# A change to a kernel

A Trainium2 kernel in raw Bass. Each change is traced through the code before it is run; then its result is given, and at the end why.

## The inputs

From the reference program:

~~~python
D_MODEL = 1024
BATCH = 1
SEQ = 512
DEPTH = 2
DEC_BATCH = 8
DEC_SEQ = 4
PAST_LEN = 4096
PAGE_SIZE = 128
N_MIXERS = 2
N_GLA = (DEPTH + 1) // 2
N_HGRN = DEPTH // 2
CHUNK = 64
GLA_HEADS = 4
GLA_KEY_DIM = D_MODEL // 2
GLA_VAL_DIM = D_MODEL
GLA_DK = GLA_KEY_DIM // GLA_HEADS
GLA_DV = GLA_VAL_DIM // GLA_HEADS
GLA_GATE_RANK = 16
GLA_GATE_NORM = 16.0
HGRN_EXPAND = 128
HGRN_HEADS = D_MODEL // HGRN_EXPAND
HGRN_F_DIM = D_MODEL
HGRN_I_DIM = D_MODEL
HGRN_DF = HGRN_F_DIM // HGRN_HEADS
HGRN_DI = HGRN_I_DIM // HGRN_HEADS
D_FF = 2816
PLE_DIM = 256
RMS_EPS = 1e-6
kernel_name = 'hybrid_gla_hgrn2_macaron_step'
_drawn_inputs = setup_inputs
def setup_inputs(seed: int = 0) -> dict:
    key = jax.random.key(seed)
    ks = iter(jax.random.split(key, 40))
    nrm = lambda shape, scale: jax.random.normal(next(ks), shape, jnp.float32) * scale
    gain = lambda shape: 1.0 + nrm(shape, 0.02)
    D = D_MODEL
    gla_in_w = 2 * GLA_KEY_DIM + 2 * GLA_VAL_DIM + GLA_GATE_RANK
    hgrn_in_w = 2 * HGRN_F_DIM + 2 * HGRN_I_DIM
    return {
        'x_prompt': nrm((BATCH, SEQ, D), 1.0),
        'x_sample': nrm((DEC_BATCH, DEC_SEQ, D), 1.0),
        'state_gla': nrm((N_GLA, DEC_BATCH, GLA_HEADS, GLA_DK, GLA_DV), 0.5),
        'state_hgrn': nrm((N_HGRN, DEC_BATCH, HGRN_HEADS, HGRN_DF, HGRN_DI), 0.5),
        'p_prompt': nrm((DEPTH, BATCH, SEQ, PLE_DIM), 1.0),
        'p_sample': nrm((DEPTH, DEC_BATCH, DEC_SEQ, PLE_DIM), 1.0),
        'ffn1_norm': gain((DEPTH, D)),
        'ffn1_w_gu': nrm((DEPTH, D, 2 * D_FF), D ** -0.5),
        'ffn1_w_down': nrm((DEPTH, D_FF, D), D_FF ** -0.5),
        'mix_norm': gain((DEPTH, D)),
        'gla_w_in': nrm((N_GLA, D, gla_in_w), D ** -0.5),
        'gla_w_gk_up': nrm((N_GLA, GLA_GATE_RANK, GLA_KEY_DIM), GLA_GATE_RANK ** -0.5),
        'gla_b_gk': nrm((N_GLA, GLA_KEY_DIM), 0.1),
        'gla_gn': gain((N_GLA, GLA_DV)),
        'gla_w_out': nrm((N_GLA, GLA_VAL_DIM, D), GLA_VAL_DIM ** -0.5),
        'hgrn_w_in': nrm((N_HGRN, D, hgrn_in_w), D ** -0.5),
        'hgrn_gn': gain((N_HGRN, HGRN_DI)),
        'hgrn_w_out': nrm((N_HGRN, HGRN_I_DIM, D), HGRN_I_DIM ** -0.5),
        'hgrn_lower_bounds': nrm((DEPTH, HGRN_F_DIM), 0.1),
        'ffn2_norm': gain((DEPTH, D)),
        'ffn2_w_gu': nrm((DEPTH, D, 2 * D_FF), D ** -0.5),
        'ffn2_w_down': nrm((DEPTH, D_FF, D), D_FF ** -0.5),
        'ple_norm': gain((DEPTH, D)),
        'ple_w_gate': nrm((DEPTH, D, D), D ** -0.5),
        'ple_w_proj': nrm((DEPTH, PLE_DIM, D), PLE_DIM ** -0.5),
        'final_norm': gain((D,)),
    }
def setup_inputs(seed=0):
    import zlib
    import numpy as np
    out = dict(_drawn_inputs(seed))
    spreads = {}
    factors = {'ffn1_norm': 3.729,
     'gla_gn': 15.034,
     'hgrn_gn': 57.296,
     'ffn2_norm': 6.566,
     'ple_norm': 64.0,
     'final_norm': 7.773}
    for name, (base, spread) in spreads.items():
        noise = np.random.default_rng([zlib.crc32(name.encode()), seed]).standard_normal(out[name].shape)
        drawn = base * np.exp(spread * noise) if base else spread * noise
        out[name] = __import__('jax').numpy.asarray(drawn.astype(out[name].dtype))
    for name, factor in factors.items():
        out[name] = (out[name] * factor).astype(out[name].dtype)
    return out
~~~

## The kernel

This version passes the check below. Parts that the changes do not touch are left out, as marked.

~~~python
from contextlib import ExitStack
import concourse.bass as bass
from concourse import mybir
ALU = mybir.AluOpType
ACT = mybir.ActivationFunctionType
F32 = mybir.dt.float32
F32R = mybir.dt.float32r
U32 = mybir.dt.uint32
P = 128
D = 1024
KT_D = D // P
T_PROMPT = 512
N_SEQ, T_SEQ = 8, 4
T_SAMPLE = N_SEQ * T_SEQ
T = T_PROMPT + T_SAMPLE
HALF = T // 2
# ... lines 17 to 22 left out
ROW_GN = 9 * KT_D
# ... lines 24 to 39 left out
LASTTILE = T - P
SROW = P - T_SAMPLE
# ... lines 42 to 64 left out
        self.gi = gi
        self.gla = gi < 2
# ... lines 67 to 103 left out
V_BANKS = [0, 1, 2, 3, 7]
# ... lines 105 to 108 left out
def _build(nc, a, o, ctx):
    def sb(name, shape, dt=F32, where=ctx):
        return where.enter_context(nc.sbuf_tensor(name, shape, dt))
    ps = ctx.enter_context(nc.psum_tensor("ps", [P, 8, 512], F32))
# ... lines 113 to 120 left out
    ones = sb("ones", [P, P])
# ... lines 122 to 128 left out
    rstd = sb("rstd", [P, T])
    rstdT = sb("rstd_tok", [P, 5])
    ssq = sb("ssq", [P, T])
    tG = sb("t_gate", [P, T])
    tU = sb("t_up", [P, T])
    DEC = sb("decay_chunk", [P, 4, NCH])
    DECS = sb("decay_seq", [P, 4, N_SEQ])
# ... lines 136 to 155 left out
        PT = sb("p_feat", [P, 2, T], F32, region)
# ... lines 157 to 160 left out
    with ExitStack() as region:
        Q = sb("q", [P, 4 * T], F32, region)
        K = sb("k", [P, 4 * T], F32, region)
        G = sb("gate_sum", [P, 4 * T], F32, region)
        V = sb("v_tok", [P, 5, VCOLS], F32, region)
        AT = sb("attn", [P, 16, P], F32, region)
        ATS = sb("attn_s", [P, 4, T_SAMPLE], F32, region)
# ... lines 168 to 172 left out
    with ExitStack() as region:
        for nm, w in (("al_q", 4 * T), ("al_k", 4 * T), ("al_g", 4 * T), ("al_v", 5 * VCOLS), ("al_at", 16 * P),
                      ("al_ats", 4 * T_SAMPLE), ("al_og", KT_D * T)):
# ... lines 176 to 179 left out
        ST = sb("states", [P, 4, VCOLS], F32, region)
    with ExitStack() as region:
        for nm, w in (("al3_q", 4 * T), ("al3_k", 4 * T), ("al3_g", 4 * T), ("al3_v", 5 * VCOLS), ("al3_at", 16 * P),
                      ("al3_ats", 4 * T_SAMPLE)):
# ... lines 184 to 196 left out
    ROWS = rstd[0:VROWS, 0:P]
# ... lines 198 to 200 left out
    gn = vecs[:, ROW_GN:ROW_GN + 3]
    bgk = vecs[:, ROW_BGK:ROW_BGK + 4]
    lbr = vecs[:, ROW_LB:VROWS].rearrange("p (l m) -> p l m", m=KT_D)
    names = (
        "raw0 raw1 raw2 raw3 hi_made lo_made mm_units pc masks_made const_dma x_in w_gkup_in p_in s0_in out_y "
        "out_state dve_const pool_const ident_made x_turned h_done uh_done sq_done u_done ssq_added norm_mm "
        "b11_made diff_u diff_hi diff_lo sums_made sum_hi sum_lo prod_mm part_copied prod_out down_scaled "
        "ln_done rstd_done tg_done up_evicted silu_done hid_mul hid_hi hid_done feat_out v_out lb_a lb_b lb_c "
        "lb_done gk_mm x_out x_made gate_abs gate_exp gate_ln ls_made c_made kx_made gd_made gd_abs gd_exp "
        "gd_ln k_made gate_made q_made kt_zero wup_zero k0_made diff_made ek_made eq_made kt_made qt_made lvl_mm lvl_out "
# ... lines 211 to 217 stand in the diff
    def pair(b):
        return ps[:, b:b + 2, 0:HALF]
    def halves(ap):
        return ap.rearrange("p (a b) -> p a b", a=2)
# ... lines 222 to 234 left out
    KTS = tU[:, 0:P]
    QTS = tU[:, P:2 * P].rearrange("p (i t) -> p i t", i=2)
    SQ = G[:, 2 * T:2 * T + 1024].rearrange("p (i n) -> p i n", i=2)
    O2 = K[:, :].rearrange("p (j t) -> p j t", j=4)
# ... lines 239 to 244 left out
    def odd_chunks(ap, step=1):
        return view(ap, P if step == 1 else 2 * P - 1, [(2 * P, 2), (step, P)])
    def chunk_of(t, x):
        return t[:, x * P:(x + 1) * P]
    def prompt_of(t, h):
        return t[:, h * T_PROMPT:(h + 1) * T_PROMPT]
    def sample_of(t, gr, h):
        t0 = gr.NH * T_PROMPT + h * T_SAMPLE
        return t[:, t0:t0 + T_SAMPLE]
    def samples(t, gr):
        return t[:, gr.NH * T_PROMPT:gr.NH * T]
# ... lines 256 to 270 left out
    DK, EQ = EX[:, 0:2 * T], EX[:, 2 * T:4 * T]
    def p_sample_col(kt):
        return HALF + 32 + kt * T_SAMPLE
    T3, T2, T1, T4 = range(4)
    S3, S1, S2, S4 = range(4)
    P7 = ssq[:, 0:HALF]
# ... lines 277 to 283 left out
        return 16 * (n // RING + 1 + (NK // 2) * sum(n >= START["ffn", f] + UP_UNITS for f in range(4)))
    def half_slot(w, base, h, n=1):
        return w[:, (base + h // 2) % RING, (h % 2) * 512:(h % 2) * 512 + n * 512]
    def nth(F, per, k, i):
        return per * (NK * F + k) + i
# ... lines 289 to 294 stand in the diff
        def load_unit(base, i, j, src, nkt, width):
            n = base + j
            slot = n % RING
            if n >= RING:
# ... lines 299 to 301 left out
        def cols(w, k0, k1, c0, n):
            v = w.rearrange("(k p) n -> p k n", p=P)
            return v[:, k0:k1, bass.ds(c0, n)]
        def ffn(F):
            l, base = F // 2, START["ffn", F]
            gu, dn = w_gu[F % 2][l], w_dn[F % 2][l]
            for j in range(UP_UNITS):
                load_unit(base, 0, j, cols(gu, 0, KT_D, (j // 2) * P + (j % 2) * F_FF, P), KT_D, P)
            for k in range(NK):
# ... lines 311 to 315 left out
                for slot, c0 in ((g, 0), (u, F_FF)):
                    sp.dma_start(RAW[:, slot, :].rearrange("p (k n) -> p k n", k=KT_D), cols(gu, 0, KT_D, c0 + (k + PLAIN) * P, P))\
                      .then_inc(raw_sem[slot], 16)
            for m in range(KT_D):
                for u, (k0, k1) in enumerate(DOWN_KT):
                    if m == 0 and u in (0, 2):
                        sp.wait_ge(s["sums_made"], nth(F, 3, NK - 2 + u // 2, 3))
                    load_unit(base + UP_UNITS, 0, m * 3 + u, cols(dn, k0, k1, m * P, P), k1 - k0, P)
        def token_loads():
            sp.dma_start(XIN[:, 0:4, :], a["x_prompt"][0].rearrange("(c p) d -> p c d", p=P)).then_inc(s["x_in"], 16)
            sp.dma_start(XIN[0:T_SAMPLE, 4, :], a["x_sample"].rearrange("b t d -> (b t) d")).then_inc(s["x_in"], 16)
        def state_loads(gr):
            st = a["state_gla"] if gr.gla else a["state_hgrn"]
# ... lines 329 to 372 left out
        def ple(l):
            n = START["ple", l]
            for i, m in enumerate(PLE_ORDER):
# ... lines 376 to 380 left out
                if i == 3:
                    sp.wait_ge(s["h_done"], 8 * (4 * l + 3) + 8)
                    sp.dma_start(PIN[:, 0:4, :], a["p_prompt"][l, 0].rearrange("(c p) d -> p c d", p=P)).then_inc(s["p_in"], 16)
                    sp.dma_start(PIN[0:T_SAMPLE, 4, :], a["p_sample"][l].rearrange("b t d -> (b t) d")).then_inc(s["p_in"], 16)
# ... lines 385 to 391 left out
        for c in range(5):
            sp.wait_ge(s["y_out_a" if c % 2 else "y_out_v"], c // 2 + 1)
            if c < 4:
                sp.dma_start(o["y_p"][0, c * P:(c + 1) * P, :], YT[:, c, :]).then_inc(s["out_y"], 16)
            else:
                sp.dma_start(o["y_s"].rearrange("b t d -> (b t) d"), YT[0:T_SAMPLE, 4, :]).then_inc(s["out_y"], 16)
# ... lines 398 to 400 left out
    def _(pe):
# ... lines 402 to 406 left out
        def products(slot, nk, k0, kt_total, bank, xh, xl, m0=0, kw=P, before=None, w0=0, cut=HALF, read=None):
# ... lines 408 to 423 left out
        def norm(e, by_token=False):
            pe.wait_ge(s["ssq_added"], 8 * e + 8)
# ... lines 426 to 428 left out
            if by_token:
                for c in range(5):
                    t0 = c * P if c < 4 else LASTTILE
                    mm = pe.matmul(ps[:, 4, 300 + c:301 + c], ssq[:, t0:t0 + P], ones[:, 0:1], start=True, stop=True)
            mm.then_inc(s["norm_mm"], 1)
        def ffn(F):
# ... lines 435 to 454 left out
            def product(h, xh, xl, bank, start):
                for k in range(KH):
                    for part, (w, x) in enumerate(((WH, xh), (WH, xl), (WL, xh))):
                        mm = pe.matmul(ps[:, bank, 0:HALF], half_slot(w, base, h)[:, k * P:(k + 1) * P], x(k),
                                       start=start and k == 0 and part == 0, stop=k == KH - 1 and part == 2,
                                       skip_group_check=True)
# ... lines 461 to 508 left out
        def feature_tile(gr, j, n):
# ... lines 510 to 538 left out
            products(n % RING, KT_D, 0, KT_D, b, UH, UL,
                     before=wait_u(e) if j == 0 and gr.g == 0 else None,
                     cut=T_PROMPT // 2 if gr.has_r <= j < gr.nfeat else HALF).then_inc(s["mm_units"], 1)
# ... lines 542 to 565 left out
        def values(gr, u, n):
            unit_ready(n)
            for c in range(5):
                t0 = c * P if c < 4 else LASTTILE
# ... lines 570 to 638 left out
        def mix(gr):
# ... lines 640 to 685 left out
            def inter(j):
                h = j // gr.vt_per_head
                for c in range(1, NCH):
                    mm = pe.matmul(ps[:, 4 + j, c * P:(c + 1) * P], ST[:, c - 1, j * P:(j + 1) * P],
                                   chunk_of(Q, h * NCH + c), start=False, stop=(c == NCH - 1), skip_group_check=True)
# ... lines 691 to 695 left out
            for j in range(4):
                h = j // gr.vt_per_head
                pe.matmul(ps[:, 1, j * 32:(j + 1) * 32], V[0:T_SAMPLE, 4, j * P:(j + 1) * P], ATS[0:T_SAMPLE, h, :],
                          start=(j == 0), stop=False, skip_group_check=True)
            pe.wait_ge(s["sq_out"], gi + 1)
            for j in range(4):
                for i in range(2):
                    mm = pe.matmul(ps[:, 1, j * 32:(j + 1) * 32], SQ[:, i, j * P:(j + 1) * P], SEL[:, i, :],
                                   start=False, stop=(j == 3 and i == 1), skip_group_check=True)
            mm.then_inc(s["os_mm"], 1)
            inter(2)
# ... lines 707 to 718 stand in the diff
            if part == 0:
                pe.wait_ge(s["kmask_made"], 2 * gi + 2)
                pe.wait_ge(s["var_ln"], 2 * gi + 1)
            else:
# ... lines 723 to 769 left out
        def ple(l):
            n = START["ple", l]
            e = 4 * l + 3
            for i, m in enumerate(PLE_ORDER):
                unit_ready(n + i)
                if m is not None:
                    if m == 0:
                        pe.wait_ge(s["h_done"], 8 * e + 6)
                    elif 2 <= m < 6:
                        pe.wait_ge(s["p_out"], 8 * l + m + 3)
                    elif m >= 6:
                        pe.wait_ge(s["ple_t"], 8 * l + m - 3)
                    products((n + i) % RING, KT_D, 0, KT_D, 2 * (m % 4), UH, UL, before=wait_u(e) if m == 0 else None,
                             read=s["u_free"] if l == 0 and m == KT_D - 1 else None).then_inc(s["mm_units"], 1)
                if m == 0:
# ... lines 785 to 792 left out
                    mm.then_inc(s["p_turned"], 1)
                if m is None:
                    for j in range(4 * (i - 2), 4 * (i - 2) + 4):
                        if j == 0:
                            pe.wait_ge(s["p_lo"], 2 * l + 2)
# ... lines 798 to 800 left out
                        elif j >= 4:
                            pe.wait_ge(s["p_out"], 8 * l + j - 3)
                        mm = products((n + i) % RING, 2, 0, 2, 2 * ((j + 2) % 4), PH, PL, m0=(j % 4) * P, kw=512)
                        mm.then_inc(s["mm_units" if j % 4 == 3 else "ple_mm"], 1)
        def turn(src, m, bank):
            for c in range(4):
                turn_chunk(psf[:, bank * 512 + c * P:bank * 512 + (c + 1) * P], src[:, c, m * P:(m + 1) * P], c)
            return pe.transpose(psf[:, bank * 512 + 4 * P:bank * 512 + 4 * P + T_SAMPLE],
                                src[0:T_SAMPLE, 4, m * P:(m + 1) * P], ident[0:T_SAMPLE, 0:T_SAMPLE])
# ... lines 810 to 831 left out
        def turn_out(c, m):
            cols = P if c < 4 else T_SAMPLE
            pe.wait_ge(s["y_made"], m + 1)
            return pe.transpose(psf[0:cols, (2 * (c % 4)) * 512 + m * P:(2 * (c % 4)) * 512 + (m + 1) * P],
                                YF[:, m, c * P:c * P + cols], ident[:, :])
        for m in range(KT_D):
            for c in range(3):
# ... lines 839 to 850 stand in the diff
                pe.wait_ge(s["ln_done"], N_LN)
            else:
                pe.wait_ge(s["y_out_v"], 1)
            for m in range(KT_D):
                mm = turn_out(c, m)
            mm.then_inc(s["y_turned"], 1)
    @block.scalar
    def _(act):
# ... lines 859 to 868 left out
        def square_out(e, m):
            act.wait_ge(s["h_done"], 8 * e + m + 1)
            act.wait_ge(s["ssq_added"], 8 * e + m - 1)
            act.activation((tG, tU)[m % 2][:, :], H[:, m, :], ACT.Square).then_inc(s["sq_done"], 1)
        def scaled_out(m):
            act.activation(YF[:, m, :], H[:, m, :], ACT.Copy, scale=gain_of(8, m)).then_inc(s["y_even"], 1)
            act.wait_ge(s["y_even"], m + 1)
            act.activation(odd_chunks(YF[:, m, :]), odd_chunks(H[:, m, :], -1), ACT.Copy, scale=gain_of(8, m))\
               .then_inc(s["y_made"], 1)
        def high_out(e, m):
            act.activation(UH[:, m, :], H[:, m, :], ACT.Copy, scale=gain_of(e, m)).then_inc(s["uh_done"], 1)
        def tile_out(e, m, mc):
            act.wait_ge(s["h_done"], m + (8 * e + 1))
            if not isinstance(m, int) or 8 * e + m >= 2:
                act.wait_ge(s["ssq_added"], m + (8 * e - 1))
# ... lines 884 to 888 left out
            act.activation((tG, tU)[mc % 2][:, :], flat_of(H, m), ACT.Square).then_inc(s["sq_done"], 1)
# ... lines 890 to 892 left out
        def norm(e, by_token=False):
# ... lines 894 to 897 left out
            act.activation(halves(rstd[:, :]), pair(4), ACT.Ln, bias=consts[:, 0:1], scale=1.0 / D).then_inc(s["ln_done"], 1)
# ... lines 899 to 902 left out
            act.activation(rstd[:, :], rstd[:, :], ACT.Exp, scale=-0.5).then_inc(s["rstd_done"], 1)
        def ffn(F):
# ... lines 905 to 935 left out
            def part_copy(k, i):
                b = 4 * (k % 2) + i
                act.wait_ge(s["prod_mm"], prod_no(F, k, ("P1", "P6")[i]))
                if k >= 2:
                    act.wait_ge(s["prod_out"], nth(F, 4, k - 2, 4))
                act.activation(ps[:, b + 1, 0:HALF], ps[:, b, 0:HALF], ACT.Copy).then_inc(s["part_copied"], 1)
# ... lines 942 to 946 left out
            def up_out(f):
# ... lines 948 to 951 left out
                act.activation(halves(tU[:, :]), pair(4 * f + 2), ACT.Copy, scale=-1.0).then_inc(s["up_evicted"], 1)
# ... lines 953 to 971 left out
            for i, (t, sign) in enumerate(((T1, -1.0), (T2, -1.0), (T3, 1.0), (T4, -1.0))):
                act.wait_ge(s["diff_u"], 16 * F + 4 * i + 4)
                act.activation(TD[:, t, 0, :], TDF[:, t, 1, :], ACT.Copy, scale=sign).then_inc(s["diff_hi"], 1)
            high_rows(0)
            up_out(0)
            silu(0)
            high_sum2(0)
# ... lines 979 to 988 stand in the diff
                part_copy(k, 1)
                if k + 1 < NK:
                    high_rows(k + 1)
                else:
# ... lines 993 to 1017 left out
        def features(gr):
            n = gr.start
            for j in range(gr.nfeat):
# ... lines 1021 to 1023 left out
                if not gr.gla and j == 4:
                    gate(gr)
                if not gr.gla and j == 6:
# ... lines 1027 to 1055 left out
        def queries(gr, h0, h1):
            act.wait_ge(s["feat_out"], gr.feat0 + 4 + h1)
            parts = [Q[:, h0 * T_PROMPT:h1 * T_PROMPT], Q[:, 4 * T_PROMPT + h0 * T_SAMPLE:4 * T_PROMPT + h1 * T_SAMPLE]]
            for q in parts:
                ins = act.activation(q, q, ACT.Silu)
            ins.then_inc(s["q_made"], 1)
        def values_out(gr, tiles):
            act.wait_ge(s["mm_units"], gr.v_unit + 4)
            act.wait_ge(s["rstd_done"], gr.norm + 1)
            for c in tiles:
                if c < 4:
                    ins = act.activation(V[:, c, :], ps[:, V_BANKS[c], :], ACT.Copy, scale=rstdT[:, c:c + 1])
                else:
                    for j in range(REP):
                        ins = act.activation(V[32 * j:32 * j + 32, c, :], ps[SROW:P, V_BANKS[c], :], ACT.Copy,
                                             scale=rstdT[SROW:P, c:c + 1])
                ins.then_inc(s["v_out"], 1)
        def level_queries(gr, l):
# ... lines 1074 to 1082 left out
            for r in range(2):
                ins = act.activation(compact(EQ, gr, L, r), query_half(G, gr, L, r), ACT.Exp, scale=gs)
            ins.then_inc(s["eq_made"], 1)
            if l == 0:
# ... lines 1087 to 1090 left out
                for r in range(2):
                    ins = act.activation(two_chunks(KTb[:, 0, :], gr, L, r), key_half(K, gr, L, r), ACT.Copy)
                ins.then_inc(s["k0_made"], 1)
# ... lines 1094 to 1098 left out
        def level_out(gr, l):
# ... lines 1100 to 1104 left out
            for r in range(2):
                for i in range(64 // L):
                    rows = slice(2 * L * i + L * r, 2 * L * i + L * r + L)
                    ins = act.activation(view(AT[rows], (P if r else L) + 2 * L * i, [(2 * P, 2 * NH), (1, L)]),
                                         view(psf[rows], 512 * b0 + 64 * r + L * i, [(P, 2 * NH), (1, L)]), ACT.Copy)
            ins.then_inc(s["lvl_out"], 1)
# ... lines 1111 to 1142 left out
        def mix(gr):
# ... lines 1144 to 1158 left out
                act.activation(KD[:, 8 * part:8 * part + 8, :].rearrange("p x k -> p (x k)"), psf[:, 0:8 * P], ACT.Copy)\
                   .then_inc(s["kd_out"], 1)
            act.wait_ge(s["feat_out"], gr.feat0 + gr.nfeat + 4)
            act.activation(OG[:, 4 * gr.g:4 * gr.g + 4, :], OG[:, 4 * gr.g:4 * gr.g + 4, :], ACT.Silu).then_inc(s["og_silu"], 1)
# ... lines 1163 to 1172 stand in the diff
            act.wait_ge(s["seqmask_made"], 2)
            for i in range(2):
                act.activation(KM(i)[:, 0:NH * P], ps[:, 0, 0:NH * P], ACT.Copy, scale=seqmask[:, i, 0:1])\
                   .then_inc(s["kmask_made"], 1)
# ... lines 1177 to 1183 left out
            act.activation(ORS[:, 0:NH, 0:T_PROMPT], ps[:, 4:4 + NH, :], ACT.Ln, bias=consts[:, 0:1], scale=1.0 / gr.V)\
               .then_inc(s["var_ln"], 1)
            act.activation(ORS[:, 0:NH, T_PROMPT:T], ps[:, 1, P:P + NH * T_SAMPLE].rearrange("p (h t) -> p h t", h=NH),
# ... lines 1187 to 1190 left out
        def out_high(l):
            for j in range(4):
                if j == 0:
                    act.wait_ge(s["og_pre"], 10 * l + 10)
# ... lines 1195 to 1202 left out
        def ple(l):
            e, n = 4 * l + 3, START["ple", l]
            def next_high(tiles):
                for k in tiles:
                    act.wait_ge(s["u_free"], k + 1)
                    high_out(e + 1, k)
            for i, m in enumerate(PLE_ORDER):
# ... lines 1210 to 1212 left out
                if m == 0:
                    norm(e)
                    for kt in range(2):
                        act.wait_ge(s["p_feat"], 2 * (2 * l + kt + 1))
                        act.activation(PH[:, kt, :], PT[:, kt, :], ACT.Copy).then_inc(s["p_hi"], 1)
# ... lines 1218 to 1277 left out
        act.activation(rstdT[0:T_SAMPLE, 4:5], rstdT[0:T_SAMPLE, 4:5], ACT.Exp, scale=-0.5).then_inc(s["rstd_done"], 1)
        act.wait_ge(s["rstd_done"], 10)
        for c in (1, 3):
            act.wait_ge(s["y_turned"], c + 1)
            act.activation(YT[:, c, :], psf[:, 1024 * c:1024 * c + D], ACT.Copy, scale=rstdT[:, c:c + 1]).then_inc(s["y_out_a"], 1)
    @block.vector
    def _(dve):
# ... lines 1285 to 1300 left out
        def ffn(F):
            base, e = START["ffn", F], 2 * F
            t1, t2 = slice(0, HALF), slice(HALF, T)
            def gate_out(f):
# ... lines 1305 to 1308 left out
                dve.tensor_tensor(halves(tG[:, :]), pair(4 * f), halves(rstd[:, :]), ALU.mult).then_inc(s["tg_done"], 1)
            def diffs():
                def td(t, i):
                    return TDF[:, t, 1, i * HALF:(i + 1) * HALF]
                for i in range(KH):
                    dve.wait_ge(s["b11_made"], 4 * F + i + 1)
                    dve.scalar_tensor_tensor(out=td(T1, i), in0=H[:, i, t2], scalar=gains[:, gain_row(e), i:i + 1],
                                             in1=SUM[:, i, 0:HALF], op0=ALU.mult, op1=ALU.subtract).then_inc(s["diff_u"], 1)
                for i in range(KH):
                    dve.wait_ge(s["diff_u"], 16 * F + i + 1)
                    dve.scalar_tensor_tensor(out=td(T2, i), in0=H[:, KH + i, t2], scalar=gains[:, gain_row(e), KH + i:KH + i + 1],
                                             in1=td(T1, i), op0=ALU.mult, op1=ALU.subtract).then_inc(s["diff_u"], 1)
# ... lines 1321 to 1323 left out
                for i in range(KH):
                    dve.scalar_tensor_tensor(out=td(T4, i), in0=H[:, KH + i, t1], scalar=gains[:, gain_row(e), KH + i:KH + i + 1],
                                             in1=td(T2, i), op0=ALU.mult, op1=ALU.subtract).then_inc(s["diff_u"], 1)
# ... lines 1327 to 1333 left out
            def sums(k):
# ... lines 1335 to 1346 left out
            def sum2(k):
# ... lines 1348 to 1351 left out
                dve.tensor_tensor(SUM[:, S2, :], SUM[:, S1, :], RAW[:, g, 0:512], ALU.add).then_inc(s["sums_made"], 1)
            def sum4(k):
# ... lines 1354 to 1357 left out
                dve.tensor_tensor(SUM[:, S4, :], SUM[:, S2, :], RAW[:, g, 512:1024], ALU.add).then_inc(s["sums_made"], 1)
# ... lines 1359 to 1366 left out
            def out11(k):
                dve.wait_ge(s["hid_mul"], NF * F + PLAIN + k)
                dve.wait_ge(s["prod_mm"], prod_no(F, k, "P2"))
                dve.tensor_tensor(tG[:, t1], ps[:, 4 * (k % 2), 0:HALF], rstd[:, t1], ALU.mult).then_inc(s["prod_out"], 1)
            def out22(k):
# ... lines 1372 to 1374 left out
                dve.tensor_tensor(tU[:, t2], ps[:, b + 1, 0:HALF], P7, ALU.add).then_inc(s["prod_out"], 1)
            def out21(k):
                b = 4 * (k % 2)
                dve.wait_ge(s["prod_mm"], prod_no(F, k, "P4"))
                dve.tensor_tensor(tU[:, t1], ps[:, b + 2, 0:HALF], P7, ALU.add).then_inc(s["prod_out"], 1)
            def out12(k):
                dve.wait_ge(s["prod_mm"], prod_no(F, k, "P3"))
                dve.tensor_tensor(tG[:, t2], ps[:, 4 * (k % 2) + 1, 0:HALF], rstd[:, t2], ALU.mult).then_inc(s["prod_out"], 1)
            def last_hidden():
# ... lines 1384 to 1386 left out
                dve.tensor_tensor(HID[:, NF - 1, :], tG[:, :], tU[:, :], ALU.mult).then_inc(s["hid_mul"], 1)
# ... lines 1388 to 1446 left out
        def feature_out(gr, j, n, dst, scale=None):
# ... lines 1448 to 1452 left out
            else:
                dve.scalar_tensor_tensor(out=halves(dst), in0=src, scalar=scale, in1=halves(rstd[:, :]),
                                         op0=ALU.mult, op1=ALU.mult).then_inc(s["feat_out"], 1)
        def head_out(gr, j, n, t, h, scale):
# ... lines 1457 to 1459 left out
            for dst, src, r in ((prompt_of(t, h).rearrange("p (a n) -> p a n", a=2), ps[:, b:b + 2, 0:2 * P], halves(rstd[:, 0:T_PROMPT])),
                                (sample_of(t, gr, h), ps[:, b + 1, 2 * P:2 * P + T_SAMPLE], rstd[:, T_PROMPT:T])):
                if scale is None:
                    ins = dve.tensor_tensor(dst, src, r, ALU.mult)
                else:
                    ins = dve.scalar_tensor_tensor(out=dst, in0=src, scalar=scale, in1=r, op0=ALU.mult, op1=ALU.mult)
            ins.then_inc(s["feat_out"], 1)
# ... lines 1467 to 1474 left out
        def features(gr):
# ... lines 1476 to 1479 left out
            if gr.gi == 1:
                dve.wait_ge(s["x_out"], 4)
                dve.tensor_copy(halves(G[:, 0:2 * T_PROMPT]), OG[:, 6:8, 0:T_PROMPT])
                dve.tensor_copy(halves(samples(G, gr)), OG[:, 6:8, T_PROMPT:T]).then_inc(s["x_made"], 1)
# ... lines 1484 to 1542 left out
        def diagonal(gr):
            dve.wait_ge(s["diag_mm"], gr.gi + 1)
            X = gr.NH * NCH
            dve.tensor_tensor(AT[:, 0:X, :], psf[:, 2048:2048 + X * P].rearrange("p (x n) -> p x n", x=X),
                              ident[:, :].rearrange("p (o n) -> p o n", o=1).to_broadcast([P, X, P]),
                              ALU.mult).then_inc(s["diag_out"], 1)
        def level_out(gr, l):
# ... lines 1550 to 1553 left out
            if l == 0:
                S = T_SAMPLE
                dve.tensor_tensor(ATS[0:S, 0:NH, :], ps[0:S, 6, 0:NH * 32].rearrange("p (x n) -> p x n", x=NH),
                                  ident[0:S, 0:S].rearrange("p (o n) -> p o n", o=1).to_broadcast([S, NH, S]),
                                  ALU.mult).then_inc(s["sdiag_out"], 1)
# ... lines 1559 to 1565 left out
            for r in range(2):
                ins = dve.copy_predicated(query_half(AT, gr, L, r), view(masks[:, l, r, :].bitcast(U32), 0, msk),
                                          compact(psf[:, 512 * b0:512 * b0 + 1024], gr, L, r))
            ins.then_inc(s["lvl_out"], 1)
            if l < 2:
                S = T_SAMPLE
                dst = ATS[0:S, 0:NH, :].rearrange("p x (n l) -> p x n l", l=2 * L)[:, :, :, L:2 * L]
# ... lines 1573 to 1575 left out
                dve.copy_predicated(dst, msk, data).then_inc(s["slvl_out"], 1)
        def level_diffs(gr, l):
# ... lines 1578 to 1584 left out
            for r in range(2):
                ins = dve.tensor_tensor(compact(DK, gr, L, r), last_key(G, gr, L, r), key_half(G, gr, L, r), ALU.subtract)
            ins.then_inc(s["diff_made"], 1)
        def level_gates(gr, l):
# ... lines 1589 to 1593 left out
            for r in range(2):
                g2 = query_half(G, gr, L, r)
                ins = dve.tensor_tensor(g2, g2, last_key(G, gr, L, r), ALU.add)
            ins.then_inc(s["gate_made"], 1)
        def level_keys(gr, l):
# ... lines 1599 to 1608 left out
            for r in range(2):
                ins = dve.tensor_tensor(two_chunks(KTb[:, l % 2, :], gr, L, r), key_half(K, gr, L, r),
                                        compact(DK, gr, L, r), ALU.mult)
            ins.then_inc(s["kt_made"], 1)
# ... lines 1613 to 1628 left out
        def gate(gr):
            k = gr.gi - 1
            dve.wait_ge(s["ls_made"], k)
            for h in range(4):
                for g in head_parts(G, gr, h):
                    ins = dve.tensor_scalar(g, g, L1M[:, gr.h0 + h:gr.h0 + h + 1], None, ALU.add)
            ins.then_inc(s["c_made"], 1)
# ... lines 1636 to 1638 left out
        def gate_diff(gr):
            dve.wait_ge(s["c_made"], gr.gi - 1)
            for h in range(4):
                for x, g in zip(head_parts(GX, gr, h), head_parts(G, gr, h)):
                    ins = dve.tensor_scalar(x, g, LLB[:, gr.h0 + h:gr.h0 + h + 1], None, ALU.subtract)
            ins.then_inc(s["gd_made"], 1)
        def gate_end(gr):
# ... lines 1646 to 1648 left out
            for h in range(4):
                for g, x in zip(head_parts(G, gr, h), head_parts(GX, gr, h)):
                    ins = dve.scalar_tensor_tensor(out=g, in0=g, scalar=LLB[:, gr.h0 + h:gr.h0 + h + 1], in1=x,
                                                   op0=ALU.max, op1=ALU.add)
            ins.then_inc(s["gate_made"], 1)
        def mix(gr):
            gi, NH = gr.gi, gr.NH
            if gr.gla:
# ... lines 1657 to 1665 left out
            if gr.gla:
# ... lines 1667 to 1671 left out
            dve.tensor_tensor(K[:, 0:NH * T], K[:, 0:NH * T], EX[:, 0:NH * T], ALU.mult).then_inc(s["kdec_made"], 1)
            dve.wait_ge(s["kdec_made"], gi + 1)
            dve.tensor_copy(KR[:, 0:NH], samples(K, gr).rearrange("p (h o t) -> p h o t", h=NH, o=1)
                            .to_broadcast([P, NH, REP, T_SAMPLE])).then_inc(s["ks_made"], 1)
            dve.wait_ge(s["chunk_exp"], gi + 1)
            dve.tensor_tensor(Q[:, 0:NH * T], Q[:, 0:NH * T], EP[:, 0:NH * T], ALU.mult)\
# ... lines 1678 to 1683 left out
            for c in range(1, NCH):
                dve.wait_ge(s["u_mm"], 4 * gi + c + 1)
                dve.wait_ge(s["s_made"], 4 * gi + c)
                for h in range(NH):
                    hv = slice(h * gr.V, (h + 1) * gr.V)
                    ins = dve.scalar_tensor_tensor(out=ST[:, c, hv], in0=ST[:, c - 1, hv], scalar=DEC[:, h, c:c + 1],
# ... lines 1690 to 1719 stand in the diff
            dve.wait_ge(s["us_mm"], 3 * gr.gi + part + 1)
            for b in SEQ_PARTS[part]:
                for h in range(gr.NH):
                    hv = slice(h * gr.V, (h + 1) * gr.V)
                    ins = dve.scalar_tensor_tensor(out=S0[:, b, hv], in0=S0[:, b, hv], scalar=DECS[:, h, b:b + 1],
                                                   in1=ps[:, US_BANKS[b % 3], hv], op0=ALU.mult, op1=ALU.add)
                ins.then_inc(s["snew_made"], 1)
# ... lines 1727 to 1730 left out
        def out_proj(l):
# ... lines 1732 to 1735 left out
            for m in range(KT_D):
# ... lines 1737 to 1740 left out
                dve.tensor_tensor(tile_of(H, m), pair(OUT_BANKS[m]), tile_of(H, m), ALU.add).then_inc(s["h_done"], 1)
# ... lines 1742 to 1744 left out
        def ple(l):
            e, n = 4 * l + 3, START["ple", l]
            def residual(m):
                dve.wait_ge(s["ple_sig"], 8 * l + m + 1)
                dve.tensor_tensor(GT[:, m, :], PX[:, m, :], GT[:, m, :], ALU.mult).then_inc(s["ple_x"], 1)
                dve.wait_ge(s["ple_x"], 8 * l + m + 1)
                dve.tensor_tensor(H[:, m, :], H[:, m, :], GT[:, m, :], ALU.add).then_inc(s["h_done"], 1)
            for i, m in enumerate(PLE_ORDER):
# ... lines 1753 to 1755 left out
                if m == 0:
                    dve.wait_ge(s["p_turned"], l + 1)
                    for kt in range(2):
                        dve.tensor_copy(PT[:, kt, 0:T_PROMPT], ps[:, 6 + kt, :]).then_inc(s["p_feat"], 1)
                        dve.tensor_copy(PT[:, kt, T_PROMPT:T], ps[:, 1, p_sample_col(kt):p_sample_col(kt) + T_SAMPLE])\
                           .then_inc(s["p_feat"], 1)
                if m is not None:
# ... lines 1763 to 1773 left out
                    dve.tensor_tensor(halves(GT[:, m, :]), pair(2 * (m % 4)), halves(rstd[:, :]), ALU.mult).then_inc(s["ple_t"], 1)
                    if m == 0:
                        for kt in range(2):
                            dve.wait_ge(s["p_hi"], 2 * l + kt + 1)
                            dve.tensor_tensor(PL[:, kt, :], PT[:, kt, :], PH[:, kt, :].bitcast(F32), ALU.subtract).then_inc(s["p_lo"], 1)
                    continue
                for j in range(4 * (i - 2), 4 * (i - 2) + 4):
                    if j % 4 == 3:
                        dve.wait_ge(s["mm_units"], n + i + 1)
                    else:
                        dve.wait_ge(s["ple_mm"], 6 * l + 3 * (j // 4) + j % 4 + 1)
                    dve.tensor_copy(halves(PX[:, j, :]), pair(2 * ((j + 2) % 4))).then_inc(s["p_out"], 1)
# ... lines 1786 to 1793 left out
        dve.memset(ones[:, :], 1.0).then_inc(s["dve_const"], 1)
# ... lines 1795 to 1810 left out
        dve.tensor_tensor(seqmask[:, :, 0:2], seqmask[:, :, 0:2], seqmask[:, :, 2:4], ALU.add).then_inc(s["seqmask_made"], 1)
        dve.wait_ge(s["seqmask_made"], 1)
        dve.tensor_tensor(seqmask[:, :, 0:1], seqmask[:, :, 0:1], seqmask[:, :, 1:2], ALU.add).then_inc(s["seqmask_made"], 1)
        dve.wait_ge(s["lb_a"], 1)
        dve.tensor_scalar(lbd[:, 4, :], lbd[:, 0, :], -1.0, None, ALU.mult).then_inc(s["lb_a"], 1)
# ... lines 1816 to 1823 left out
        for l in range(2):
            ffn(2 * l)
            if l == 1:
                bounds()
            for g in range(2):
                features(GROUPS[2 * l + g])
                mix(GROUPS[2 * l + g])
# ... lines 1831 to 1838 stand in the diff
            dve.wait_ge(s["y_turned"], c + 1)
            dve.tensor_scalar(YT[0:rows, c, :], psf[0:rows, 1024 * (c % 4):1024 * (c % 4) + D], rstdT[0:rows, c:c + 1],
                              None, ALU.mult).then_inc(s["y_out_v"], 1)
    @block.gpsimd
    def _(pool):
        def square_in(e, m, mc, first):
            pool.wait_ge(s["sq_done"], m + (8 * e + 1))
            if first:
                pool.tensor_copy(ssq[:, :], (tG, tU)[mc % 2][:, :]).then_inc(s["ssq_added"], 1)
            else:
# ... lines 1849 to 1855 stand in the diff
                if f < PLAIN:
                    pool.wait_ge(s["up_evicted"], PLAIN * F + f + 1)
                else:
                    pool.wait_ge(s["prod_out"], nth(F, 4, f - PLAIN, 4))
                pool.wait_ge(s["silu_done"], NF * F + f + 1)
                pool.tensor_tensor(HID[:, f, :], tG[:, :], tU[:, :], ALU.mult).then_inc(s["hid_mul"], 1)
            squares(2 * F + 1)
        def mix(gr):
# ... lines 1864 to 1870 left out
            if gr.g == 0:
                pool.wait_ge(s["ssq_added"], 8 * gr.norm + 8)
            else:
                pool.wait_ge(s["lvl_mm"], LEVELS * gi)
            pool.memset(tU[:, 0:P], 0.0).then_inc(s["kt_zero"], 1)
            for l in range(LEVELS):
# ... lines 1877 to 1880 left out
                if l == 0:
                    pool.wait_ge(s["feat_out"], gr.feat0 + gr.nfeat)
                    if not gr.gla:
                        pool.wait_ge(s["q_made"], 2 * (gi - 1))
                if l < 2:
                    pool.tensor_tensor(QTS[:, l, 0:NH * 16].rearrange("p (n l) -> p n l", l=L),
                                       sample_blocks(Q, gr, L)[1], sample_compact(EQ, gr, L), ALU.mult)
                for r in range(2):
                    ins = pool.tensor_tensor(compact(QTb[:, l % 2, :], gr, L, r), query_half(Q, gr, L, r),
                                             compact(EQ, gr, L, r), ALU.mult)
# ... lines 1891 to 1897 stand in the diff
        pool.memset(mirror[:, :], 0.0).then_inc(s["pc"], 1)
        pool.memset(masks[:], 1.0).then_inc(s["pc"], 1)
        pool.memset(seqmask[:], 1.0).then_inc(s["pc"], 1)
        pool.memset(SEL[:], 0.0).then_inc(s["pc"], 1)
# ... lines 1902 to 1908 left out
        for l in range(LEVELS):
            L = 1 << l
# ... lines 1911 to 1960 left out
~~~

## The check

Each version is built for the chip and then run in the instruction-level simulator with its race detector on. The run must end, and the outputs must be finite and agree with the reference within bounds. A version can fail by a data race, a semaphore race, a deadlock, NaN or inf, wrong values, a read of memory that it has not written, or a refusal by the build. The simulator fills memory that was never written with NaN and refuses most reads of bytes that still belong to an earlier tile.

## Change 1, to the kernel above

~~~diff
--- before.py
+++ after.py
@@ -211,7 +211,7 @@
         "diag_mm diag_out sdiag_out slvl_out chunk_exp qin_made ksuf_made ksuf_exp kdec_made dec_made "
         "kd_turned kds_turned vec_turned vec_made kd_out u_mm s_made kmask_made us_mm snew_made o_mm os_mm "
         "sq_mm sq_out ks_made seqmask_made os_out o_out osq_made var_mm var_ln ors_made og_pre og_silu og_made og_made_p out_hi out_lo ple_t ple_sig "
-        "p_turned p_feat p_hi p_lo p_out ple_mm ple_x u_free y_even y_made y_turned ssq_turned y_out_a y_out_v"
+        "p_turned p_feat p_hi p_lo p_out ple_mm ple_x u_free y_even y_made y_turned ssq_turned y_out_a y_out_v osq_added"
     ).split()
     s = {n: ctx.enter_context(nc.semaphore(n)) for n in names}
     raw_sem = [s["raw0"], s["raw1"], s["raw2"], s["raw3"]]
@@ -289,6 +289,9 @@
     def prod_no(F, k, i):
         n = 7 * k + {"P1": 0, "P6": 2, "P2": 3, "P7": 4, "P5": 5, "P4": 6, "P3": 8}[i]
         return 7 * NK * F + min(max(n, 1), 7 * NK)
+    SAMPLE_PART = 3
+    def part_no(j):
+        return j + 1 if j < 2 else j + 2
     block = ctx.enter_context(nc.Block())
     @block.sync
     def _(sp):
@@ -707,12 +710,13 @@
             inter(3)
             for h in range(NH):
                 vt = gr.vt_per_head
-                pe.wait_ge(s["osq_made"], 5 * gi + (h + 1) * vt + 1)
-                pe.wait_ge(s["og_pre"], 5 * gi + (h + 1) * vt + 1)
+                pe.wait_ge(s["osq_made"], 5 * gi + max(part_no((h + 1) * vt - 1), SAMPLE_PART))
+                pe.wait_ge(s["og_pre"], 5 * gi + part_no(h))
+                if gr.gla:
+                    pe.wait_ge(s["osq_added"], 2 * gi + h + 1)
                 for t0, t1, dst in ((0, T_PROMPT, ps[:, 4 + h, :]),
                                     (T_PROMPT, T, ps[:, 1, P + h * T_SAMPLE:P + (h + 1) * T_SAMPLE])):
-                    for t in range(vt):
-                        mm = pe.matmul(dst, ones[:, :], O2[:, h * vt + t, t0:t1], start=(t == 0), stop=(t == vt - 1))
+                    mm = pe.matmul(dst, ones[:, :], O2[:, h * vt, t0:t1], start=True, stop=True)
             mm.then_inc(s["var_mm"], 1)
         def sequences(gr, part):
             gi, bs = gr.gi, SEQ_PARTS[part]
@@ -839,12 +843,17 @@
                 mm = turn_out(c, m)
                 if m == KT_D - 1:
                     mm.then_inc(s["y_turned"], 1)
-        pe.wait_ge(s["ssq_added"], 8 * 8 + 8)
-        pe.wait_ge(s["ssq_turned"], 1)
-        for c in range(5):
-            cols = P if c < 4 else T_SAMPLE
-            tokens = rstd[:, c // 2 * P:c // 2 * P + P] if c % 2 else ssq[:, c * P:c * P + cols]
-            mm = pe.matmul(ps[0:cols, 6, c:c + 1], tokens, ones[:, 0:1], start=True, stop=True)
+        pe.wait_ge(s["ssq_added"], 8 * 8 + 7)
+        for i, sums in enumerate((ssq, tU)):
+            if i:
+                pe.wait_ge(s["sq_done"], 8 * 8 + 8)
+            pe.wait_ge(s["ssq_turned"], i + 1)
+            for c in range(5):
+                cols = P if c < 4 else T_SAMPLE
+                t0 = (2 * i + c // 2) * P
+                tokens = rstd[:, t0:t0 + P] if c % 2 else sums[:, c * P:c * P + cols]
+                mm = pe.matmul(ps[0:cols, 6, c:c + 1], tokens, ones[:, 0:1], start=(i == 0 and c == 0), stop=(i == 1 and c == 4),
+                               skip_group_check=True)
         mm.then_inc(s["norm_mm"], 1)
         for c in range(3, 5):
             if c == 3:
@@ -979,10 +988,10 @@
             high_sums(0)
             for k in range(NK):
                 high_corner(k)
+                part_copy(k, 0)
                 if k == 0:
                     up_out(1)
                     silu(1)
-                part_copy(k, 0)
                 high_sum4(k)
                 if k:
                     silu(k + PLAIN - 1)
@@ -1163,10 +1172,11 @@
             act.wait_ge(s["sq_mm"], gi + 1)
             act.wait_ge(s["dec_made"], 2 * gi + 2)
             act.activation(SQ, ps[:, 2:4, :], ACT.Copy).then_inc(s["sq_out"], 1)
-            act.wait_ge(s["os_mm"], gi + 1)
-            act.activation(O2[:, :, T_PROMPT:T], ps[:, 1, 0:P].rearrange("p (j t) -> p j t", j=4), ACT.Square)\
-               .then_inc(s["osq_made"], 1)
             for j in range(4):
+                if j == 2:
+                    act.wait_ge(s["os_mm"], gi + 1)
+                    act.activation(O2[:, :, T_PROMPT:T], ps[:, 1, 0:P].rearrange("p (j t) -> p j t", j=4), ACT.Square)\
+                       .then_inc(s["osq_made"], 1)
                 act.wait_ge(s["o_mm"], 4 * gi + j + 1)
                 act.activation(O2[:, j, 0:T_PROMPT], ps[:, 4 + j, :], ACT.Square).then_inc(s["osq_made"], 1)
             act.wait_ge(s["os_mm"], gi + 1)
@@ -1690,30 +1700,40 @@
                                                    in1=ps[:, c % 2, hv], op0=ALU.mult, op1=ALU.add)
                 ins.then_inc(s["s_made"], 1)
             dve.wait_ge(s["og_silu"], gi + 1)
-            dve.wait_ge(s["os_mm"], gi + 1)
-            dve.wait_ge(s["osq_made"], 5 * gi + 1)
             og4 = OG[:, 4 * gr.g:4 * gr.g + 4, :]
             o_s = ps[:, 1, 0:P].rearrange("p (j t) -> p j t", j=4)
             step = gr.vt_per_head
-            for j in range(step):
-                col = j if gr.gla else 2
-                og = og4[:, j::step, T_PROMPT:T]
-                ins = dve.scalar_tensor_tensor(out=og, in0=og, scalar=gn[:, col:col + 1], in1=o_s[:, j::step, :],
-                                               op0=ALU.mult, op1=ALU.mult)
-            ins.then_inc(s["og_pre"], 1)
+            def sample_part():
+                dve.wait_ge(s["os_mm"], gi + 1)
+                dve.wait_ge(s["osq_made"], 5 * gi + SAMPLE_PART)
+                for j in range(step):
+                    col = j if gr.gla else 2
+                    og = og4[:, j::step, T_PROMPT:T]
+                    ins = dve.scalar_tensor_tensor(out=og, in0=og, scalar=gn[:, col:col + 1], in1=o_s[:, j::step, :],
+                                                   op0=ALU.mult, op1=ALU.mult)
+                ins.then_inc(s["og_pre"], 1)
+            def add_squares(h):
+                dve.wait_ge(s["osq_made"], 5 * gi + max(part_no(2 * h + 1), SAMPLE_PART))
+                dve.tensor_tensor(O2[:, 2 * h, :], O2[:, 2 * h, :], O2[:, 2 * h + 1, :], ALU.add).then_inc(s["osq_added"], 1)
             for j in range(4):
+                if j == 2:
+                    sample_part()
                 col = j % 2 if gr.gla else 2
                 og = og4[:, j, 0:T_PROMPT]
                 dve.wait_ge(s["o_mm"], 4 * gi + j + 1)
-                dve.wait_ge(s["osq_made"], 5 * gi + j + 2)
+                dve.wait_ge(s["osq_made"], 5 * gi + part_no(j))
                 dve.scalar_tensor_tensor(out=og, in0=og, scalar=gn[:, col:col + 1], in1=ps[:, 4 + j, :],
                                          op0=ALU.mult, op1=ALU.mult).then_inc(s["og_pre"], 1)
+                if gr.gla and j == 2:
+                    add_squares(0)
+            if gr.gla:
+                add_squares(1)
             if gr.g == 1:
                 out_low(gr.layer, 0, 0, 2)
                 out_low(gr.layer, 1, 2, 4)
             for j in range(2):
                 og = OG[:, 4 * gr.g + j, :]
-                dve.wait_ge(s["og_pre"], 5 * gi + j + 2)
+                dve.wait_ge(s["og_pre"], 5 * gi + SAMPLE_PART)
                 dve.wait_ge(s["ors_made"], N_HEADS[gi] + j // gr.vt_per_head + 1)
                 dve.tensor_tensor(og, og, ORS[:, j // gr.vt_per_head, :], ALU.mult).then_inc(s["og_made"], 1)
         def sequences(gr, part):
@@ -1831,8 +1851,10 @@
             out_proj(l)
             ffn(2 * l + 1)
             ple(l)
-        dve.wait_ge(s["ssq_added"], 8 * 8 + 8)
+        dve.wait_ge(s["ssq_added"], 8 * 8 + 7)
         dve.tensor_copy(rstd[:, 0:2 * P].rearrange("p (a t) -> p a t", a=2), odd_chunks(ssq[:, :], -1)).then_inc(s["ssq_turned"], 1)
+        dve.wait_ge(s["sq_done"], 8 * 8 + 8)
+        dve.tensor_copy(rstd[:, 2 * P:4 * P].rearrange("p (a t) -> p a t", a=2), odd_chunks(tU[:, :], -1)).then_inc(s["ssq_turned"], 1)
         dve.wait_ge(s["rstd_done"], 10)
         for c in (0, 2, 4):
             rows = P if c < 4 else T_SAMPLE
@@ -1849,7 +1871,7 @@
                 pool.wait_ge(s["ssq_added"], m + 8 * e)
                 pool.tensor_tensor(ssq[:, :], ssq[:, :], (tG, tU)[mc % 2][:, :], ALU.add).then_inc(s["ssq_added"], 1)
         def squares(e):
-            for m in range(KT_D):
+            for m in range(KT_D if e < 8 else KT_D - 1):
                 square_in(e, m, m, m == 0)
         def ffn(F):
             for f in range(NF - 1):
@@ -1891,7 +1913,7 @@
                 ins.then_inc(s["qt_made"], 1)
             for j in (2, 3):
                 og = OG[:, 4 * gr.g + j, :]
-                pool.wait_ge(s["og_pre"], 5 * gi + j + 2)
+                pool.wait_ge(s["og_pre"], 5 * gi + part_no(j))
                 pool.wait_ge(s["ors_made"], N_HEADS[gi] + j // gr.vt_per_head + 1)
                 pool.tensor_tensor(og, og, ORS[:, j // gr.vt_per_head, :], ALU.mult).then_inc(s["og_made_p"], 1)
         pool.memset(ident[:, :], 0.0).then_inc(s["pc"], 1)
~~~

### Trace

1. Hunks in order.
 - `SAMPLE_PART = 3` and `part_no(j)` are new. `part_no` gives 1, 2, 4, 5 for j = 0..3.
 - PE variance loop: new thresholds on `osq_made` and `og_pre`, a GLA-only wait on `osq_added`, and one matmul per head into bank 4+h and bank 1 columns P and up.
 - PE tail: the last norm becomes ten matmuls into bank 6 columns 0..4, over `ssq`, `tU` and `rstd[:, 0:4P]`.
 - ACT ffn: `part_copy(k, 0)` moves ahead of `up_out(1)` and `silu(1)` at k = 0.
 - ACT mix: the sample square (bank 1 to O2) moves between j = 1 and j = 2.
 - DVE mix: `sample_part` moves to before j = 2, `add_squares` writes O2, and the `og_pre` numbers are changed.
 - DVE tail: waits at 71, plus a second turn of `tU` into `rstd[:, 2P:4P]`.
 - Pool: `squares(8)` makes 7 trips, and the `og_pre` wait uses `part_no(j)`.

2. Numbering on ACT. The `osq_made` increments run j=0 →1, j=1 →2, sample →3, j=2 →4, j=3 →5, all above 5·gi. DVE increments `og_pre` in the same order: 1, 2, sample 3, then 4, 5. Both total five per group, so `og_pre` at 10·l+10 in `out_high` still means both groups. Pool waits 4 and 5 for j = 2, 3, and both lie past the sample part. DVE's `og_made` for j = 0, 1 waits 3, which covers parts 0, 1 and the sample.

3. Can the new order deadlock? ACT waits `os_mm` before j=2. PE issues the `os_mm` increment before `inter(2)` and needs only `sq_out` for it, which ACT gives before the loop. DVE's `sample_part` needs `os_mm` and `osq_made` 3, neither of which needs DVE's later work. `add_squares(0)` needs `osq_made` 3 and `add_squares(1)` needs 5. There is no cycle here.

4. Does ACT now overwrite K too early, since O2 is K? The j=0 square writes K[0:512] and j=1 writes K[544:1056]. In GLA the second reaches the sample keys from 1024. Their printed DVE reader is the KR copy (`ks_made`), which precedes the `s_made` updates on DVE's in-order queue. `inter` uses ST, the product of those updates, before `o_mm`; the PE waits on them are left out. The prompt transposes of K precede ACT's own `kd_out` copy. Nothing printed shows a late reader.

5. `add_squares` in GLA: h=0 adds O2 slots 0 and 1 over all T columns. `osq_made` 3 covers squares 0, 1 and all four sample slices. h=1 adds slots 2 and 3 after 5. PE waits `osq_added` 2·gi+h+1, which is 1, 2 for gi=0 and 3, 4 for gi=1. ACT's concurrent square j=3 writes slot 3 while DVE writes slot 0, so they are disjoint. Operands are SBUF fp32. The sum then goes through `ones` in one matmul, equal to the old two-matmul sum up to rounding.

6. Banks of the variance matmuls in GLA, NH=2, vt=2. At h=0 PE writes bank 4. Its readers were ACT j=0 (`osq_made` 3) and DVE j=0 (`og_pre` 1). PE then writes bank 1 at P..P+31. The bank 1 readers are ACT's sample square (3, awaited) and DVE's `sample_part` (`og_pre` 3, not awaited). `osq_added` closes this: `add_squares(0)` follows `sample_part` and j=2 in DVE's queue, which the Trainium skill's PSUM page gives as strict FIFO.

7. The same in HGRN, NH=4, vt=1, where the `osq_added` wait is skipped.
 - h=0: `osq_made` ≥ 5·gi+max(1,3) = 5·gi+3, `og_pre` ≥ 5·gi+1.
 - h=1: max(2,3) = 3, `og_pre` ≥ 5·gi+2.
 - h=2: 4 and 4. h=3: 5 and 5.

 DVE's `sample_part` reads `o_s = ps[:, 1, 0:P]` after `os_mm` and `osq_made` 5·gi+3, and signals `og_pre` 5·gi+3. At h=0 PE writes `ps[:, 1, P:P+32]` in the same bank, on all 128 partitions. Does any wait put that after the DVE read? `osq_made` 3 releases both sides, and `og_pre` 1 and 2 are reached before `sample_part`. Nothing reverses the order either. So PE's h=0 and h=1 bank 1 writes are unordered with DVE's read.

8. Are disjoint columns enough to excuse it? The Trainium skill's PSUM page says that TensorE writing and VectorE reading one bank and quadrant at once is a collision, disjoint columns included, and that guards go by bank. In the old code PE waited `og_pre` 5·gi+2 at h=0, which was past the sample part (then number 1). The change lost that edge for HGRN. PE writes bank 4 first with a 512-column fp32 matmul, so the actual overlap may be small, but the ordering edge is absent on every schedule.

9. Tail. The m=7 square goes to `tU`, since 7 % 2 = 1, and `sq_done` reaches 72. Pool stops at 71 after adding m=0..6. PE and DVE wait 71 for `ssq` and 72 for `tU`. `ssq_turned` 1 and 2 match the two turns. `rstd` columns: i=0 uses 0 and P; i=1 uses 2P and 3P up to 512 of 544. The sample slice is `sums[:, 512:544]`.

10. Bank 6 bits. Start at i=0, c=0 clears bank 6 over four quadrants. Columns 1..4 then find clear bits and overwrite, and the i=1 pass adds. Turned outputs c=0..2 use banks 0..5, and c=3 (banks 6, 7) waits `ln_done`. The tail is sound.

11. `part_copy(0, 0)` waits `prod_mm` at `prod_no` = 7·NK·F+1, then writes bank 1 from bank 0. `up_out(1)` evicts banks 6, 7. Whether the first product waits on f=1's eviction lies in PE lines left out. Bank numbers suggest that it needs only f=0's banks 0..3. The increment order of `part_copied` is unchanged.

12. Weighing. The finding is step 7: in both HGRN groups the PE variance writes to bank 1 for h = 0 and 1 have no order against DVE's sample read of bank 1. Values would stay right in the simulator, so the race detector should speak first. The remaining doubts are whether the detector sees this bank conflict at disjoint columns, and the unseen PE lines of step 11. The forecast is a data race, a PSUM bank conflict.

Verdict before the run: it fails with a data race (chance of passing: 25 in 100).

### Result

The version failed with a data race.

~~~text
PsumBankConflict: PSUM bank conflict (core 0): PE WRITE(ps) and the earlier DVE READ(ps) both use PSUM bank 1, partitions 0-31, and nothing orders them: the earlier instruction is DVE instruction #1512 and engine PE is only synchronized with DVE instructions through #1510.
Prior Instruction I-26512 : DVE TensorScalarPtr wait:S[osq_made]>=13 out=[dt.float32@out_gate_set+512:[[4352, 128], [544, 4], [1, 32]]] in=[dt.float32@out_gate_set+512:[[4352, 128], [544, 4], [1, 32]], dt.float32@vectors_set+74:[[95, 128], [1, 1]], dt.float32@ps_set+512:[[4096, 128], [1, 128]]] op0=AluOpType.mult reverse0=False op1=AluOpType.mult reverse1=False apply_transpose=False is_tensor_scalar_addr=False is_scalar_tensor_tensor=True is_tensor_tensor_scan=False negate_second_output=False  update:S[og_pre]++1
Current Instruction I-13852 :  PE Matmult out=[dt.float32@ps_set+640:[[4096, 128], [1, 32]]] in=[dt.float32@k_set+512:[[2176, 128], [1, 32]], dt.float32@ones_set:[[128, 128], [1, 128]]] start_tensor_calc=True stop_tensor_calc=True tile_size=(128, 128) tile_position=(0, 0) 
~~~

## Trying a fix

Step 7 found it: `osq_made` ≥ 13 is 5·2+3, so gi = 2. The DVE read is `sample_part`; PE's `ps_set+640` is bank 1 from column P, h = 0, released at `og_pre` 11. PE must wait for `SAMPLE_PART` at h = 0 and 1.

~~~diff
--- before.py
+++ after.py
@@ -712,5 +712,5 @@
                 vt = gr.vt_per_head
                 pe.wait_ge(s["osq_made"], 5 * gi + max(part_no((h + 1) * vt - 1), SAMPLE_PART))
-                pe.wait_ge(s["og_pre"], 5 * gi + part_no(h))
+                pe.wait_ge(s["og_pre"], 5 * gi + max(part_no(h), SAMPLE_PART))
                 if gr.gla:
                     pe.wait_ge(s["osq_added"], 2 * gi + h + 1)
~~~

PE now waits for `og_pre` 13 before the bank 1 write at h = 0, so DVE's sample read is finished; gi = 3 is covered likewise. No cycle arises: PE issues `os_mm` and every `inter` product before this loop, and ACT's squares need nothing from it. The GLA groups already pass that count through `osq_added`. No count changes. The tail, which the failed run had not reached, is the remaining risk. Chance of passing: 88 in 100.

The patched version passed the check.

The run confirms that the order on `og_pre` was the missing one, and the check found no second fault behind it; the patched version was not run on a chip. The patch cures the fault and keeps the change. It gives up an overlap: in the HGRN groups the bank 4 and 5 products of h = 0 and 1 also wait for the sample part. No run tested the tail hunks alone. The try's argument against a cycle rests in part on left-out lines: of the `inter` calls only `inter(2)` and `inter(3)` are printed, and the `o_mm` increments are not; the passing run met no deadlock.

## Why change 1 failed

The deciding rule comes from the PSUM page of the Trainium skill: two engines on one bank and quadrant need an order, disjoint columns included. Before the change the sample part came first in the `og_pre` count and PE waited `5 * gi + (h + 1) * vt + 1`, at least two per group, so the read was covered. On a chip an overlap raises `PSUM_COLLISION` and mostly corrupts the read; whether the two meet in time was not tested.

The trace in hindsight. Step 7 decided it, and it holds, as does the old threshold that step 8 recalls.

The result settles step 12's doubt whether the detector objects at disjoint columns: it does. The message names only h = 0 of gi = 2; the failing run shows nothing of h = 1 or of the other HGRN group. Steps 3, 4 and 11 rest in part on left-out PE lines. Step 3 says that `os_mm` needs only `sq_out`, which is too strong: the products behind it also read `V` and `ATS`, which other engines write. Step 11 guessed from bank numbers. The patched version keeps those edits and the tail of steps 9 and 10, and no fault showed there. The pass does not test step 6's GLA reasoning, because the patched wait asks for `SAMPLE_PART` in the GLA groups too. The failing run does: it went through gi = 0 and 1 without a report.

To carry over. When a change moves one step among the increments of a shared counter, recompute every wait's number for each head layout, and check that the wait, or another chain of waits, still orders every other engine's access to the same PSUM bank and quadrant, disjoint columns included.
